# A change to a kernel

A Trainium2 kernel in raw Bass. Each change is traced through the code before it is run; then its result is given, and at the end why.

## The inputs

From the reference program:

~~~python
D_MODEL = 1024
BATCH = 1
SEQ = 512
DEPTH = 1
SSM_WIDTH = 512
SSM_GROUP = 16
SSM_GROUPS = SSM_WIDTH // SSM_GROUP
SSM_STATE = 64
DT_MIN = 0.001
DT_MAX = 0.1
N_HEADS = 8
N_KV_HEADS = 2
HEAD_DIM = 64
Q_PER_KV = N_HEADS // N_KV_HEADS
ATTN_WIDTH = N_HEADS * HEAD_DIM
KV_WIDTH = N_KV_HEADS * HEAD_DIM
WINDOW = 128
BLOCK = 128
SPLITS = (SSM_WIDTH,
          SSM_WIDTH + ATTN_WIDTH,
          SSM_WIDTH + ATTN_WIDTH + KV_WIDTH,
          SSM_WIDTH + ATTN_WIDTH + 2 * KV_WIDTH,
          SSM_WIDTH + ATTN_WIDTH + 2 * KV_WIDTH + D_MODEL)
IN_COLS = SSM_WIDTH + ATTN_WIDTH + 2 * KV_WIDTH + 2 * D_MODEL
N_GROUPS = 4
EXPERTS_PER_GROUP = 4
N_EXPERTS = N_GROUPS * EXPERTS_PER_GROUP
TOP_K = 2
D_EXPERT = 256
EPS = 1e-6
NEG = -1e30
kernel_name = "hybrid_s5_swa_sink_hmoe"
~~~

The reference program's inputs, by name, type and shape:

~~~text
x: float32 [1, 512, 1024]
norm_mix: float32 [1, 1024]
w_in: float32 [1, 1024, 3328]
ssm_lam_re: float32 [1, 32, 64]
ssm_lam_im: float32 [1, 32, 64]
ssm_log_dt: float32 [1, 32]
ssm_b_re: float32 [1, 32, 64, 16]
ssm_b_im: float32 [1, 32, 64, 16]
ssm_c_re: float32 [1, 32, 16, 64]
ssm_c_im: float32 [1, 32, 16, 64]
ssm_d: float32 [1, 512]
w_ssm_glu_val: float32 [1, 512, 1024]
w_ssm_glu_gate: float32 [1, 512, 1024]
q_norm: float32 [1, 64]
k_norm: float32 [1, 64]
attn_sinks: float32 [1, 8]
w_attn_up: float32 [1, 512, 1024]
w_out: float32 [1, 1024, 1024]
norm_ffn: float32 [1, 1024]
w_coarse: float32 [1, 1024, 4]
w_fine: float32 [1, 1024, 16]
w_expert_up: float32 [1, 16, 1024, 512]
w_expert_down: float32 [1, 16, 256, 1024]
~~~

## The kernel

This version passes the check below. Parts that the changes do not touch are left out, as marked.

~~~python
import math
from contextlib import ExitStack
import concourse.bass as bass
from concourse import mybir
F32 = mybir.dt.float32
F32R = mybir.dt.float32r
I32 = mybir.dt.int32
U32 = mybir.dt.uint32
ALU = mybir.AluOpType
ACT = mybir.ActivationFunctionType
AX_X = mybir.AxisListType.X
P = 128
EPS = 1e-6
MAGIC = 1.5 * 2.0 ** 23
TWO_PI_HIGH = 6.28125
TWO_PI_LOW = 2.0 * math.pi - TWO_PI_HIGH
HIDE = 1e30
GELU_IN = math.sqrt(2.0 / math.pi)
GELU_CUBE = 0.044715
def hybrid_layer(nc, x, norm_mix, w_in, lam_re, lam_im, log_dt, b_re, b_im, c_re, c_im, d_skip,
                 w_glu_val, w_glu_gate, q_norm, k_norm, sinks, w_attn_up, w_out, norm_ffn,
                 w_coarse, w_fine, w_up, w_down, out):
    SEQ, D = x.shape[1], x.shape[2]
    DC = D // P
    TT = SEQ // P
    SSM_W = d_skip.shape[1]
    CT_ = SSM_W // P
    GROUPS, STATE = lam_re.shape[1], lam_re.shape[2]
    GCH = b_re.shape[3]
    ST = GROUPS * STATE // P
    SPC = ST // CT_
    SUB = 4
    CH = SEQ // SUB
    TCH = 2 * GCH
    HEADS, HD = sinks.shape[1], q_norm.shape[1]
    KVH = 2
    QPK = HEADS // KVH
    AW = HEADS * HD
    KW = KVH * HD
    NG = w_coarse.shape[2]
    NE = w_fine.shape[2]
    EPG = NE // NG
    DE = w_down.shape[2]
    UP_N = 2 * DE
    CAP = P
    MORE = SEQ // CAP - 1
    LISTS = [0, 2, NE // 2, NE]
    NQ = TT * KVH
    assert CH == P and TCH * SUB == P and SPC * TCH == P and HD * 2 == P and UP_N == 512
    h2_rows = nc.dram_tensor("h2_rows", [SEQ, D], F32, kind="Internal").ap()
    out_rows = out[0]
    with ExitStack() as ctx:
        def sb(name, shape, dt=F32):
            return ctx.enter_context(nc.sbuf_tensor(name, shape, dt))
        def sem(name):
            return ctx.enter_context(nc.semaphore(name))
        SLOT = DC * 512
        DOWN = 2 * D
        SSM_FLOATS = 2 * 512 + 2 * 512 + 2 * SPC * (SUB + 1) * TCH + 512 + 2 * 512 + 2 * 512 + 2 * 512 + 6 * 512
        PIECE = DC * 256
        sizes = dict(raw=2 * PIECE, pair=4 * PIECE, ht=2 * SLOT, uz=CT_ * 512, qy=4 * 512, gs=SLOT, ga=SLOT, u4=ST * CH,
                     att=3 * 1024, v=TT * KW, kt=KVH * SEQ, rot=4 * SPC * CH // 2, ssm=max(SSM_FLOATS, 4 * DOWN + 6 * 256))
        arena_at = (nc.sbuf_base + 31) // 32 * 32
        front = ("raw", "pair", "ht")
        n_front = sum(sizes[name] for name in front)
# ... lines 66 to 70 left out
        def part(name, start, size, /, **dims):
            o = at[name] + start
            v = arenas[0][:, o:o + size] if name in front else arenas[1][:, o - n_front:o - n_front + size]
            if dims:
                v = v.rearrange("row (%s) -> row %s" % (" ".join(dims), " ".join(dims)),
                                **{k: d for k, d in list(dims.items())[1:]})
            return v
        def rounded(name, where, start, shape):
            return nc.alloc_sbuf_tensor_at(name, shape, F32R, offset=arena_at + 4 * (at[where] + start))
        raw = [part("raw", s * PIECE, PIECE) for s in range(2)]
        places = [("pair", 0), ("pair", 2 * PIECE), ("ht", 0), ("ht", 2 * PIECE)]
# ... lines 82 to 110 left out
        def R(i):
            return part("att", i * P, P)[0:ST, :]
        o = 0
        ssm = {}
# ... lines 115 to 118 left out
        def spart(name, start=0, size=None, /, **dims):
            return part("ssm", ssm[name][0] + start, size or ssm[name][1], **dims)
        Bre, Bim = (spart(n, s=ST, c=TCH) for n in ("Bre", "Bim"))
        Cre, Cim = (spart(n, s=ST, c=TCH) for n in ("Cre", "Cim"))
        NCL = SPC * (SUB + 1) * TCH
# ... lines 124 to 139 left out
        act_e = [part("ssm", 4 * DOWN + 1024 + 256 * i, 256) for i in range(2)]
        pick = [rounded(f"pick{i}", "rot", 512 * i, [P, TT, CAP])[:] for i in range(2)]
        ident = sb("ident", [P, P])
        before = sb("before", [P, P])
        ones = sb("ones", [P, P])
        slot_no = sb("slot_no", [P, CAP])
        neg_dist = sb("neg_dist", [P, 2 * P], F32R)
        dist_raw = part("rot", 0, 2 * P)
# ... lines 148 to 177 left out
        rs_ = sb("rs_", [P, 16, TT])
        tg = rounded("tg", "att", 1024, [P, NE, TT, 4])
        pos = sb("pos", [P, NE, TT])
        cnt = sb("cnt", [P, NE])
        flag_f = sb("flag_f", [P, 1])
# ... lines 183 to 187 left out
        def bank(name):
            return ctx.enter_context(nc.psum_tensor(name, [P, 512], F32))
        pj = [bank("pj0"), bank("pj1")]
        tp = [bank("tp0"), bank("tp1")]
        sc = [bank("sc0"), bank("sc1")]
        mb = [bank("m0"), bank("m1")]
        const_ready = sem("const_ready")
# ... lines 195 to 234 left out
        dve_chain, pool_chain = sem("dve_chain"), sem("pool_chain")
        pick_done, idx_full, idx_done = (sem(n) for n in ("pick_done", "idx_full", "idx_done"))
        gathered = [sem("gathered0"), sem("gathered1")]
        x2_stored, y_added = sem("x2_stored"), sem("y_added")
# ... lines 239 to 255 left out
        for i in range(2 * DC + 1):
# ... lines 257 to 264 left out
            if i % 2 == 0 and i >= 2:
                pj_order += [("av", i // 2 - 1)]
        n_pj, n_tp = len(pj_order), len(tp_order)
        def uses(order, key):
            n = order.index(key)
            return n, n % 2, n // 2
        KV0 = SSM_W + AW
        G0 = KV0 + 2 * KW
# ... lines 273 to 275 left out
        NP = len(pieces)
        P_U, P_QKV, P_G, P_M, P_OUT = 0, 2, 5, 5 + DC, 5 + 2 * DC
        NOUT = NP - P_OUT
        SPLITS = {0: P_QKV + 2, TT + 1: P_G}
        on_pool = [n for n in range(NP) if n == 0 or P_G < n < P_M]
        on_dve = [n for n in range(NP) if n not in on_pool]
        def split_place(n):
            if P_QKV < n < P_G:
                return 4 + n - P_QKV - 1
            return n % 2 if n < P_OUT + 2 else 2 + n % 2
        slots = [places[split_place(P_OUT + e)] for e in range(4)] + [("uz", 0)]
        NU = len(slots)
        ring = [part(name, o, SLOT) for name, o in slots]
        up_low = [rounded(f"up_low{s}", name, o, [P, SLOT]) for s, (name, o) in enumerate(slots)]
        def piece_size(n):
            return 3 * 512 if pieces[n][0] == "merge" else PIECE
        def piece_used(eng, n):
            if n < P_QKV:
                eng.wait_ge(pj_full, pj_order.index(("u", 2 * n + 1)) + 1)
            elif n < P_G:
                eng.wait_ge(pj_full, pj_order.index(("qkv", TT - 1 if n == P_QKV else 2 * TT - 1)) + 1)
            elif n < P_M:
                eng.wait_ge(pj_full, pj_order.index(("gate", 2 * (n - P_G) + 1)) + 1)
            elif n < P_OUT:
                eng.wait_ge(mg_full, 3 * (n - P_M + 1))
            else:
                eng.wait_ge(pj_full, n_pj + NOUT * (TT - 1) + (n - P_OUT) // 2 * 2 + 2)
        def low_ready(eng, n):
            if n in on_pool:
                eng.wait_ge(low_done_p, on_pool.index(n) + 1)
            else:
                eng.wait_ge(low_done_v, on_dve.index(n) + 1)
        def piece_loads(n):
            return sum(16 * (3 if pieces[j][0] == "merge" else 1) for j in range(n % 2, n + 1, 2))
        def split_high(n):
            nc.scalar.wait_ge(raw_loaded[n % 2], piece_loads(n))
            if n >= P_OUT + 2:
                piece_used(nc.scalar, P_OUT - 1)
            elif P_QKV < n < P_G:
                nc.scalar.wait_ge(tp_full, tp_order.index(("ct", 1)) + 1)
            elif n >= 2:
                piece_used(nc.scalar, n - 4 if P_G <= n < P_G + 2 else n - 2)
            z = piece_size(n)
            nc.scalar.activation(w_high[split_place(n)][:, 0:z], raw[n % 2][:, 0:z], ACT.Copy).then_inc(high_done, 1)
        def split_low(eng, n):
            eng.wait_ge(high_done, n + 1)
            z = piece_size(n)
            s = split_place(n)
            eng.tensor_tensor(w_low[s][:, 0:z], raw[n % 2][:, 0:z], w_high[s][:, 0:z].bitcast(F32), ALU.subtract
                              ).then_inc(low_done_p if n in on_pool else low_done_v, 1)
        def half(h):
            return slice(h * SLOT // 2, (h + 1) * SLOT // 2)
        def piece_w(n, /, **dims):
            z = piece_size(n)
            pat = "p (%s) -> p %s" % (" ".join(dims), " ".join(dims))
            return [w[split_place(n)][:, 0:z].rearrange(pat, **dims) for w in (w_high, w_low)]
        def zy_parts(dst):
            early = slice(0, SEQ - P)
            return [(dst[:, 0:CT_ - 1, :], zT[:, 0:CT_ - 1, :]), (dst[:, CT_:, early], qT[:, :, early]),
                    (dst[:, CT_:, SEQ - P:], qT[:, :, SEQ - P:]), (dst[:, CT_ - 1, :], zT[:, CT_ - 1, :])]
        def merge_banks(m):
            return [pj[0], sc[0], mb[0]] if m % 2 == 0 else [pj[1], sc[1], mb[1]]
        def merge_tmp(m):
            return part("att", (m % 2) * 1536, 1536, f=3, t=SEQ)
        def bc(v, shape):
            return v.broadcast_to(shape)
        block = ctx.enter_context(nc.Block())
        ctx.enter_context(nc.allow_non_contiguous_dma(reason="small parameters"))
        @block.sync
        def _(sp):
            for t in range(TT):
                sp.dma_start(x_in[:, t, :], x[0, t * P:(t + 1) * P, :]).then_inc(x_loaded[t], 16)
            def load_piece(n):
                kind, c0 = pieces[n]
                if n >= 2:
                    low_ready(sp, n - 2)
                done = raw_loaded[n % 2]
                if kind == "merge":
                    v = raw[n % 2][:, 0:1536].rearrange("p (f k n) -> p f k n", f=3, k=4)
                    for f, w in enumerate((w_glu_gate, w_glu_val, w_attn_up)):
                        sp.dma_start(v[:, f], w[0, :, c0:c0 + P].rearrange("(k p) n -> p k n", p=P)).then_inc(done, 16)
                else:
                    w = w_in if kind == "in" else w_out
                    sp.dma_start(raw[n % 2].rearrange("p (k n) -> p k n", k=DC),
                                 w[0, :, c0:c0 + 256].rearrange("(k p) n -> p k n", p=P)).then_inc(done, 16)
            load_piece(0)
            load_piece(1)
# ... lines 363 to 391 left out
            def load_up(e):
                sp.dma_start(ring[e % NU].rearrange("p (k n) -> p k n", k=DC),
                             w_up[0, e].rearrange("(k p) n -> p k n", p=P)).then_inc(ring_loaded[e % NU], 16)
# ... lines 395 to 420 left out
        def _(g):
            n_pool = [0]
            def link(ins):
                n_pool[0] += 1
                ins.then_inc(pool_chain, 1)
                g.wait_ge(pool_chain, n_pool[0])
# ... lines 427 to 433 left out
            def inverse_root(dst, src, width, ready, n, done):
                g.wait_ge(ready, n)
                g.tensor_tensor(dst, src, half_col[:, 0:width], ALU.pow).then_inc(done, 1)
# ... lines 437 to 440 left out
            g.affine_select(out=before[:], in_=ones[:], compare_op=ALU.is_gt, fill=0.0, base=0,
                            pattern=[[1, P]], channel_multiplier=-1).then_inc(const_ready, 1)
            g.iota(slot_no[:], pattern=[[1, CAP]], base=0, channel_multiplier=0,
                   allow_small_or_imprecise_dtypes=True).then_inc(const_ready, 1)
            g.iota(tok_id[:], pattern=[[P, TT]], base=0, channel_multiplier=1,
# ... lines 446 to 457 left out
            def rotations(c):
# ... lines 459 to 466 left out
                while m < CH // 2:
# ... lines 468 to 475 left out
                    w = m - 1
                    er, ei = (bc(v[:, :, m:m + 1], [P, SPC, w]) for v in (Ec, Es))
                    ar, ai = Ec[:, :, 1:m], Es[:, :, 1:m]
                    tq = et[:, :, :, 0:w]
# ... lines 480 to 488 left out
            for j in range(2 * TT):
                H = KVH if j < TT else HEADS
# ... lines 491 to 498 left out
            def gather(e):
                if e >= 2:
                    g.wait_ge(xt_full, 2 * (e - 1))
                g.indirect_dma_start(xg[e % 2], None, h2_rows,
                                     bass.IndirectOffsetOnAxis(idx_all[:, e:e + 1], 0)).then_inc(gathered[e % 2], 16)
            def add_rows(e):
                g.wait_ge(y_scaled, 2 * (e + 1))
                if e:
                    g.wait_ge(y_added, 16 * e)
                g.indirect_dma_start(out_rows, bass.IndirectOffsetOnAxis(idx_all[:, e:e + 1], 0), y_out[e % 2], None,
                                     compute_op=ALU.add).then_inc(y_added, 16)
            for t in range(TT):
                g.wait_ge(h2_stored[t], 16)
            for e in range(NE):
                if e == 5:
                    g.wait_ge(x2_stored, 16 * TT)
                if e >= 5:
                    add_rows(e - 5)
                if e in LISTS:
                    g.wait_ge(idx_done, LISTS.index(e) + 1)
                gather(e)
            for e in range(NE - 5, NE):
# ... lines 521 to 535 left out
        def _(act):
# ... lines 537 to 571 left out
            for j in range(2 * TT):
                n, b, _ = uses(pj_order, ("qkv", j))
                W = KW if j < TT else AW
# ... lines 575 to 585 left out
            def high_zy(n, ready, count):
                act.wait_ge(ready, count)
                dst, src = zy_parts(h_high)[n]
                act.activation(dst, src, ACT.Copy).then_inc(zy_high, 1)
            for i in range(2 * DC + 1):
# ... lines 591 to 635 left out
                if i % 2 == 0 and i < 2 * DC:
                    a = i // 2
                    W = 2 * P if a >= KVH else P
# ... lines 639 to 646 left out
                if i % 2 == 0 and i < 2 * DC:
                    a = i // 2
                    W = 2 * P if a >= KVH else P
# ... lines 650 to 676 left out
            def merged_high(m):
                act.wait_ge(merged_done, m + 1)
                act.activation(m_high[:, m, :], merge_tmp(m)[:, 1, :], ACT.Copy).then_inc(m_high_done, 1)
# ... lines 680 to 701 left out
            def high_up(e, h):
                if h == 0:
                    act.wait_ge(ring_loaded[e % NU], 16 * (e // NU + 1))
                    if e >= 2:
                        act.wait_ge(up_full, e - 1)
                act.activation(up_high[e % 2][:, half(h)], ring[e % NU][:, half(h)], ACT.Copy).then_inc(up_high_done, 1)
            def high_rows(e):
                for f in range(2):
                    act.wait_ge(xt_full, e * 2 + (f + 1))
                    act.activation(xt_high[e % 2][:, 4 * f:4 * f + 4, :], tp[f][:].rearrange("p (k n) -> p k n", k=4),
                                   ACT.Copy).then_inc(xt_high_done, 1)
            def turned_act(e):
                act.wait_ge(at_full, e + 1)
                act.activation(actT[e % 2], sc[1][:, 0:2 * P].rearrange("p (k n) -> p k n", k=2), ACT.Copy).then_inc(at_done, 1)
            def rows_out(e):
                b = e % 2
                if e >= 2:
                    act.wait_ge(y_added, 16 * (e - 1))
                act.wait_ge(dn_full, e + 1)
                for h in range(2):
                    act.activation(y_out[b][:, h * 512:(h + 1) * 512], mb[h][:], ACT.Copy,
                                   scale=gate_all[:, e:e + 1]).then_inc(y_scaled, 1)
# ... lines 724 to 750 left out
            with act.If(over > 0):
                act.wait_ge(y_added, 16 * NE)
                with act.Fori(0, MORE) as j:
                    with act.Fori(0, NE) as e:
                        act.wait_ge(o_up, j * NE + e + 1)
                        act.activation(th_e[0], pj[0][:, 0:DE], ACT.Tanh, scale=0.5).then_inc(o_th, 1)
                        act.wait_ge(o_at, j * NE + e + 1)
                        act.activation(actT[0], sc[1][:, 0:2 * P].rearrange("p (k n) -> p k n", k=2), ACT.Copy).then_inc(o_atd, 1)
                        act.wait_ge(o_dn, j * NE + e + 2)
                        for h in range(2):
# ... lines 761 to 764 left out
        def _(v):
            n_dve = [0]
            def mark(ins):
                n_dve[0] += 1
                ins.then_inc(dve_chain, 1)
            def settle():
                v.wait_ge(dve_chain, n_dve[0])
            def link(ins):
                mark(ins)
                settle()
            tt, ts, stt = v.tensor_tensor, v.tensor_scalar, v.scalar_tensor_tensor
            def scale_tile(t):
                v.wait_ge(rstd_done, t + 1)
                stt(xn[:, t, :], x_in[:, t, :], rstd[:, t:t + 1], mix_gain, ALU.mult, ALU.mult).then_inc(xn_done, 1)
            def norm2(t):
                if t == 0:
                    v.wait_ge(ffn_gain_loaded, 16)
                    for n in range(NP - 2, NP):
                        low_ready(v, n)
                if t >= 2:
                    v.wait_ge(h2_scaled, t - 1)
                    v.wait_ge(tp_full, n_tp + 2 * (t - 1))
                v.wait_ge(x2_done, NOUT * (t + 1))
                tt(xg[t % 2], x2[:, t, :], ffn_gain, ALU.mult).then_inc(n2_done, 1)
                v.wait_ge(sq_done, TT + t + 1)
                mean_var(ssq[:, TT + t:TT + t + 1], D)
            def norm2_turned(t):
                if t >= 2:
                    v.wait_ge(lg_full, t - 1)
                for f in range(2):
                    v.wait_ge(tp_full, n_tp + 2 * t + f + 1)
                    v.tensor_copy(xgT[t % 2][:, 4 * f:4 * f + 4, :], tp[f][:].rearrange("p (k n) -> p k n", k=4)
                                  ).then_inc(h2T_done, 1)
            def mean_var(dst, n):
                ts(dst, dst, 1.0 / n, EPS, ALU.mult, ALU.add).then_inc(var_done, 1)
# ... lines 800 to 812 left out
            def turned_low(n):
                t, f = n // 2, n % 2
                _, b, _ = uses(tp_order, ("h", t, f))
                v.wait_ge(h_high_done, n + 1)
                hs = (slice(None), slice(4 * f, 4 * f + 4), slice(t * P, (t + 1) * P))
                tt(h_low[hs], tp[b][:].rearrange("p (k n) -> p k n", k=4), h_high[hs].bitcast(F32), ALU.subtract
                   ).then_inc(tp_free[b], 1)
# ... lines 820 to 870 left out
            def cmul(dst, a, b_, tmp):
                mark(tt(tmp(0), a[0], b_[0], ALU.mult))
                mark(tt(tmp(1), a[1], b_[1], ALU.mult))
                mark(tt(tmp(2), a[0], b_[1], ALU.mult))
                mark(tt(tmp(3), a[1], b_[0], ALU.mult))
                settle()
                mark(tt(dst[0], tmp(0), tmp(1), ALU.subtract))
                mark(tt(dst[1], tmp(2), tmp(3), ALU.add))
                settle()
# ... lines 880 to 917 left out
            def qk_variance(j):
                H = KVH if j < TT else HEADS
                v.wait_ge(qk_evac, j + 1)
                link(v.tensor_reduce(qss[:, j, 0:H], qk_sq[j % 2][:, 0:H, :], AX_X, ALU.add))
                ts(qss[:, j, 0:H], qss[:, j, 0:H], 1.0 / HD, EPS, ALU.mult, ALU.add).then_inc(qk_var, 1)
# ... lines 923 to 935 left out
            def qk_turned(j):
                n, b, used = uses(tp_order, ("qkt", j))
                v.wait_ge(tp_full, n + 1)
                t = j % TT
                nh = KVH if j < TT else HEADS // 2
                src = tp[b][:, 0:nh * P].rearrange("p (h n) -> p h n", h=nh)
                if j < TT:
                    v.tensor_copy(kT[:, :, t * P:(t + 1) * P], src).then_inc(tp_free[b], 1)
                else:
                    ts(qT[:, :, t * P:(t + 1) * P], src, qg[:, 2:3], None, ALU.mult).then_inc(tp_free[b], 1)
                v.wait_ge(tp_free[b], used + 1)
                v.sem_inc(qT_done, 1)
            def input_weights(c):
                s0 = slice(c * SPC, (c + 1) * SPC)
                if c:
                    v.wait_ge(tp_full, uses(tp_order, ("w", c - 1, 1))[0] + 1)
                br, bi = Bre[:, s0], Bim[:, s0]
                mark(v.tensor_copy(w1[:, 0, :, SUB - 1, :], br))
                mark(v.tensor_copy(w1[:, 1, :, SUB - 1, :], bi))
                J = SUB - 1
                a, b_ = (bc(pw_down[:, f, :, s0].rearrange("p j (s o) -> p s j o", o=1), [P, SPC, J, TCH]) for f in range(2))
                cmul((w1[:, 0, :, 0:J, :], w1[:, 1, :, 0:J, :]), (steps(br, J), steps(bi, J)), (a, b_), lambda k: lt(k, J))
                v.sem_inc(w1_done, 1)
            def steps(w, n):
                return bc(w.rearrange("p s (o c) -> p s o c", o=1), [P, SPC, n, TCH])
            def lt(k, n):
                m = tb[k + 1] if k < 3 else weight_tmp
                return m.rearrange("p s (j c) -> p s j c", j=SUB)[:, :, 0:n, :]
            def output_weights(c):
                s0 = slice(c * SPC, (c + 1) * SPC)
# ... lines 966 to 969 left out
                mark(v.tensor_copy(CLim[:, :, 0, :], cn))
                a, b_ = (bc(pw[:, f, 1:, s0].rearrange("p j (s o) -> p s j o", o=1), [P, SPC, SUB, TCH]) for f in range(2))
                cr, cn = steps(cr, SUB), steps(cn, SUB)
                t = [lt(k, SUB) for k in range(4)]
# ... lines 974 to 982 left out
            def score_max(a):
                blk, kv = a // KVH, a % KVH
                W = 2 * P if blk else P
                v.wait_ge(sc_full, a + 1)
                st = lambda i: smx[:, a % 2, i, :]
                for b in range(2):
                    mark(v.tensor_reduce(smx[:, a % 2, 0, b::2], sc[b][:].rearrange("p (h k) -> p h k", h=2)[:, :, 0:W],
                                         AX_X, ALU.max))
                settle()
# ... lines 992 to 995 left out
            def softmax_sum(a):
                st = lambda i: smx[:, a % 2, i, :]
                v.wait_ge(exp_done, (QPK + 1) * (a + 1))
                link(tt(st(4), st(4), st(3), ALU.add))
                v.reciprocal(st(5), st(4)).then_inc(sum_ready, 1)
            def scan_tile(c):
# ... lines 1002 to 1005 left out
                X, Y = (mb[i][:].rearrange("p (q n) -> p q n", q=SPC) for i in range(2))
# ... lines 1007 to 1015 left out
                for q in range(SPC):
                    dec = bc(prm[:, 4, c * SPC + q:c * SPC + q + 1], [P, CH])
                    mark(v.tensor_tensor_scan(tb[1][:, q, :], dec, tb[0][:, q, :], 0.0, ALU.mult, ALU.add))
                    mark(v.tensor_tensor_scan(tb[3][:, q, :], dec, tb[2][:, q, :], 0.0, ALU.mult, ALU.add))
                settle()
                L = slice(0, CH - 1)
# ... lines 1022 to 1035 left out
            def low_zy(n):
                v.wait_ge(zy_high, n + 1)
                dst, src = zy_parts(h_low)[n]
                tt(dst, src, zy_parts(h_high)[n][0].bitcast(F32), ALU.subtract).then_inc(zy_low, 1)
# ... lines 1040 to 1089 left out
            def merged_low(m):
                v.wait_ge(m_high_done, m + 1)
                mark(tt(m_low[:, m, :], merge_tmp(m)[:, 1, :], m_high[:, m, :].bitcast(F32), ALU.subtract))
                settle()
                v.sem_inc(m_low_done, 1)
            v.wait_ge(gates_done, 2 * DC)
            for m in range(DC):
                G, V, A = merge_banks(m)
# ... lines 1098 to 1111 left out
            for t in range(TT):
                if t:
                    norm2(t - 1)
                for p_ in range(NOUT):
# ... lines 1116 to 1119 left out
                    if t == 0:
                        v.wait_ge(pj_full, n_pj + n + 1)
                        got = pj[n % 2][:, 0:256]
                    else:
                        v.wait_ge(pj_full, n_pj + NOUT * t + p_ // 2 * 2 + 2)
                        got = pj[p_ // 2][:, (1 - p_ % 2) * 256:(2 - p_ % 2) * 256]
                    stt(xs, got, 0.5, xs, ALU.mult, ALU.add).then_inc(x2_done, 1)
                    if t and p_ == NOUT // 2 - 1:
                        norm2_turned(t - 1)
# ... lines 1129 to 1131 left out
            for n in (0, 3):
                mark(v.tensor_copy(tg[:, :, :, n], bc(tok_id[:, :].rearrange("p (o t) -> p o t", o=1), [P, NE, TT])))
            mark(v.memset(rt[:, 7, 0:1, :], 0.0))
            v.wait_ge(lg_full, TT)
            v.wait_ge(rstd_done, 2 * TT)
            for t in range(TT):
                mark(ts(lg[:, t, :], sc[0][:, t * (NG + NE):(t + 1) * (NG + NE)], rstd[:, TT + t:TT + t + 1], None, ALU.mult))
            settle()
            r = lambda i, n=NE: rt[:, i, :, 0:n]
            s_ = lambda i: rs_[:, i, :]
            col = lambda i: s_(i).rearrange("p (t o) -> p t o", o=1)
            rev = lambda n: bc(e_rev[:, NE - n:NE].rearrange("p (o n) -> p o n", o=1), [P, TT, n])
            def first_max(dst, src, top, n):
                link(tt(r(11, n), src, bc(col(top), [P, TT, n]), ALU.is_equal))
                link(tt(r(11, n), r(11, n), rev(n), ALU.mult))
                link(v.tensor_reduce(s_(15), r(11, n), AX_X, ALU.max))
                link(tt(dst, r(11, n), bc(col(15), [P, TT, n]), ALU.is_equal))
            coarse, fine = lg[:, :, 0:NG], lg[:, :, NG:NG + NE]
            link(v.tensor_reduce(s_(0), coarse, AX_X, ALU.max))
            tt(r(0, NG), coarse, bc(col(0), [P, TT, NG]), ALU.subtract).then_inc(r_dve, 1)
            v.wait_ge(const_ready, 10)
            first_max(r(1, NG), coarse, 0, NG)
            link(ts(r(1, NG), r(1, NG), HIDE, -HIDE, ALU.mult, ALU.add))
            link(tt(r(2).rearrange("p t (g e) -> p t g e", g=NG), fine.rearrange("p t (g e) -> p t g e", g=NG),
                    bc(r(1, NG).rearrange("p t (g o) -> p t g o", o=1), [P, TT, NG, EPG]), ALU.add))
            link(v.tensor_reduce(s_(1), r(2), AX_X, ALU.max))
            first_max(r(3), r(2), 1, NE)
# ... lines 1159 to 1174 left out
            link(tt(s_(10), s_(9), s_(6), ALU.mult))
            link(tt(r(8), r(3), bc(col(9), [P, TT, NE]), ALU.mult))
            link(tt(r(9), r(5), bc(col(10), [P, TT, NE]), ALU.mult))
            ev = lambda w: w.rearrange("p t e -> p e t")
            link(tt(r(8), r(8), r(9), ALU.add))
            link(v.tensor_copy(tg[:, :, :, 1], ev(r(8))))
            mark(tt(tg[:, :, :, 2], ev(r(8)), tg[:, :, :, 1].bitcast(F32), ALU.subtract))
            settle()
            v.wait_ge(lg_full, TT + 1)
            link(v.tensor_copy(r(10), sc[0][:, 0:TT * NE].rearrange("p (t e) -> p t e", t=TT)))
            mark(ts(r(7), r(6), -1.0, 1.0, ALU.mult, ALU.add))
            v.wait_ge(lg_full, TT + 2)
            count = bc(mb[0][:, 0:NE].rearrange("p (o e) -> p o e", o=1), [P, TT, NE])
            link(tt(r(8), bc(tok_id[:].rearrange("p (t o) -> p t o", o=1), [P, TT, NE]), count, ALU.add))
            link(stt(r(8), r(10), -2.0, r(8), ALU.mult, ALU.add))
            link(tt(r(8), r(8), r(7), ALU.mult))
            tt(pos[:].rearrange("p e t -> p t e"), r(10), r(8), ALU.add).then_inc(route_done, 1)
            v.wait_ge(route_done, 1)
            def fill_lists(k):
                lo, hi = LISTS[k], LISTS[k + 1]
                for e in range(lo, hi):
                    if e >= 2:
                        v.wait_ge(idx_full, e - 1)
                    tt(pick[e % 2], bc(slot_no[:].rearrange("p (o n) -> p o n", o=1), [P, TT, CAP]),
                       bc(pos[:, e, :].rearrange("p (t o) -> p t o", o=1), [P, TT, CAP]), ALU.is_equal).then_inc(pick_done, 1)
                v.wait_ge(idx_full, hi)
                c0 = 128 + 64 * (k // 2)
                got = sc[k % 2][:, c0:c0 + 4 * (hi - lo)].rearrange("p (e n) -> p e n", n=4)
                v.tensor_copy(idx_all[:, lo:hi], got[:, :, 0])
                v.tensor_reduce(gate_all[:, lo:hi], got[:, :, 1:3], AX_X, ALU.add).then_inc(idx_done, 1)
            fill_lists(0)
            fill_lists(1)
            v.wait_ge(lg_full, TT + 2)
            link(v.tensor_reduce(flag_f[:], mb[0][:, 0:NE], AX_X, ALU.max))
            v.tensor_scalar(flag[0:1, 0:1], flag_f[0:1, 0:1], float(CAP), None, ALU.is_gt).then_inc(flag_done, 1)
            def low_rows(e):
                for f in range(2):
                    v.wait_ge(xt_high_done, e * 2 + (f + 1))
                    fs = (slice(None), slice(4 * f, 4 * f + 4), slice(None))
                    tt(xt_low[e % 2][fs], tp[f][:].rearrange("p (k n) -> p k n", k=4), xt_high[e % 2][fs].bitcast(F32),
                       ALU.subtract).then_inc(xt_done, 1)
            def low_up(e, h):
                v.wait_ge(up_high_done, e * 2 + (h + 1))
                tt(up_low[e % NU][:, half(h)], ring[e % NU][:, half(h)], up_high[e % 2][:, half(h)].bitcast(F32), ALU.subtract
                   ).then_inc(up_low_done, 1)
            def swiglu(e):
                b = e % 2
                v.wait_ge(th_done, e + 1)
                stt(a1_e[b], th_e[b], 1.0, pj[b][:, 0:DE], ALU.add, ALU.mult).then_inc(act_done, 1)
                v.wait_ge(act_done, e * 2 + 1)
                stt(act_e[b], a1_e[b], 0.5, pj[b][:, DE:UP_N], ALU.mult, ALU.mult).then_inc(act_done, 1)
            low_rows(0)
            low_up(0, 0)
            low_up(0, 1)
            for e in range(NE):
                if e == 3:
                    fill_lists(2)
                if e + 1 < NE:
                    low_up(e + 1, 0)
                    low_up(e + 1, 1)
                    low_rows(e + 1)
                swiglu(e)
            over = v.value_load(flag[0:1, 0:1], min_val=0, max_val=1)
            with v.If(over > 0):
                v.wait_ge(y_added, 16 * NE)
                with v.Fori(0, MORE) as j:
                    ts(pos[:], pos[:], float(-CAP), None, ALU.add).then_inc(o_pos, 1)
                    v.wait_ge(o_pos, j + 1)
                    v.sem_inc(gather_turn, 1)
                    with v.Fori(0, NE) as e:
                        tt(pick[0], bc(slot_no[:].rearrange("p (o n) -> p o n", o=1), [P, TT, CAP]),
                           bc(pos[:, bass.ds(e, 1), :].rearrange("p e (t o) -> p (e t) o", o=1), [P, TT, CAP]),
                           ALU.is_equal).then_inc(o_pick, 1)
                        v.wait_ge(o_idxf, j * NE + e + 1)
                        v.tensor_copy(idx[:, 0:1], sc[0][:, 128:129])
                        v.tensor_reduce(gate[:, 0:1], sc[0][:, 129:131], AX_X, ALU.add).then_inc(o_idx, 1)
                        v.wait_ge(o_xt, j * NE + e + 1)
                        for f in range(2):
# ... lines 1253 to 1260 left out
        def _(pe):
            def fill(order, frees, key):
                n, b, used = uses(order, key)
                if used:
                    pe.wait_ge(frees[b], used)
                return b
            pe.wait_ge(const_ready, 3)
            for t in range(TT):
# ... lines 1269 to 1274 left out
            def product(dst, terms, first=True, last=True):
                for i, ((sh, sl), (mh, ml)) in enumerate(terms):
                    pe.matmul(dst, sh, mh, start=first and i == 0, stop=False)
                    pe.matmul(dst, sh, ml, start=False, stop=False)
                    ins = pe.matmul(dst, sl, mh, start=False, stop=last and i == len(terms) - 1)
                return ins
            def piece_ready(n):
                pe.wait_ge(high_done, n + 1)
                low_ready(pe, n)
# ... lines 1284 to 1287 left out
            for c in range(CT_):
# ... lines 1289 to 1291 left out
                b = fill(pj_order, pj_free, ("u", c))
                c0 = c % 2 * P
                product(pj[b][:], [(both(w, k, slice(c0, c0 + P)), both(h_hl, k, slice(None))) for k in range(DC)]
                        ).then_inc(pj_full, 1)
                if c == 0:
# ... lines 1297 to 1308 left out
            def turn_qk(j):
                pe.wait_ge(qk_norm, j + 1)
                b = fill(tp_order, tp_free, ("qkt", j))
                for k in range(KVH if j < TT else HEADS // 2):
                    ins = pe.transpose(tp[b][:, k * P:(k + 1) * P],
                                       qk_nrm[j % 2][:, 2 * k:2 * k + 2, :].rearrange("p h d -> p (h d)"), ident[:])
                ins.then_inc(tp_full, 1)
# ... lines 1316 to 1332 left out
            def scores(a):
                blk, kv = a // KVH, a % KVH
                W = 2 * P if blk else P
# ... lines 1336 to 1341 left out
                for h in range(QPK):
                    hh = kv * QPK + h
                    ps = slice((hh % 2) * HD, (hh % 2) * HD + HD)
                    dst = sc[h % 2][:, (h // 2) * 2 * P:(h // 2) * 2 * P + W]
                    pe.matmul(dst, slope_eye[:, hh, :], neg_dist[:, 2 * P - W:], start=True, stop=False)
                    ins = pe.matmul(dst, qT[ps, hh // 2, t0:t0 + P], kT[ps, kv, t0 + P - W:t0 + P], start=False, stop=True)
                ins.then_inc(sc_full, 1)
            def turn_probs(a):
                blk = a // KVH
                pe.wait_ge(p_done, QPK * (a + 1))
                for f in range(2 if blk else 1):
                    b = fill(tp_order, tp_free, ("pt", a, f))
                    for h in range(QPK):
                        ins = pe.transpose(tp[b][:, h * P:(h + 1) * P], probs[a % 2][:, h, f * P:(f + 1) * P], ident[:])
                    ins.then_inc(tp_full, 1)
# ... lines 1357 to 1371 left out
            def turn_input_weights(c):
                pe.wait_ge(w1_done, c + 1)
                for f in range(2):
                    b = fill(tp_order, tp_free, ("w", c, f))
                    for q in range(SPC):
                        ins = pe.transpose(tp[b][:, q * P:(q + 1) * P], w1[:, f, q].rearrange("p i c -> p (i c)"), ident[:])
                    ins.then_inc(tp_full, 1)
            def own_inputs(c):
                pe.wait_ge(cl_done, c + 1)
                b = fill(tp_order, tp_free, ("k", c))
                for q in range(SPC):
                    s = c * SPC + q
                    dst = tp[b][0:TCH, q * P:(q + 1) * P]
                    pe.matmul(dst, Bre[:, s, :], CLre[:, q, 0:SUB, :], start=True, stop=False)
                    ins = pe.matmul(dst, Bim[:, s, :], CLim[:, q, 0:SUB, :], start=False, stop=True)
                ins.then_inc(tp_full, 1)
            def chunk_inputs(c):
                pe.wait_ge(w1T_done, 2 * (c + 1))
                pe.wait_ge(u4_loaded, 16 * SUB * SPC)
                if c:
                    pe.wait_ge(yv_done, c)
                    pe.wait_ge(y_evac, c)
                for q in range(SPC):
                    for f in range(2):
                        ins = pe.matmul(mb[f][:, q * P:(q + 1) * P], w1T[:, f, q, :], u4[:, c * SPC + q, :], start=True, stop=True)
                ins.then_inc(bu_full, 1)
            def chunk_outputs(c):
                pe.wait_ge(S_done, c + 1)
                pe.wait_ge(toep_done, SUB * (c + 1))
                yb = mb[0][:].rearrange("p (j c) -> p j c", j=SUB)
                for q in range(SPC):
                    dst = yb[:, :, q * TCH:(q + 1) * TCH]
                    pe.matmul(dst, u4[:, c * SPC + q, :], toep[:, q, :], start=q == 0, stop=False, skip_group_check=True)
                for q in range(SPC):
                    dst = yb[:, :, q * TCH:(q + 1) * TCH]
                    pe.matmul(dst, Sre[:, q, :], CLre[:, q, 1:, :], start=False, stop=False, skip_group_check=True)
                    ins = pe.matmul(dst, Sim[:, q, :], CLim[:, q, 1:, :], start=False, stop=q == SPC - 1, skip_group_check=True)
                ins.then_inc(y_full, 1)
            def turn_outputs(c):
                pe.wait_ge(y_evac, c + 1)
                yt = tb[0].rearrange("p q n -> p (q n)")
                for j in range(SUB):
                    ins = pe.transpose(mb[1][:, j * P:(j + 1) * P], yt[:, j * P:(j + 1) * P], ident[:])
                ins.then_inc(z_full, 1)
            for i in range(2 * DC + 1):
                if i < 2 * DC:
# ... lines 1418 to 1420 left out
                    b = fill(pj_order, pj_free, ("gate", i))
                    c0 = i % 2 * P
                    product(pj[b][:], [(both(w, k, slice(c0, c0 + P)), both(h_hl, k, slice(None))) for k in range(DC)]
                            ).then_inc(pj_full, 1)
                if i == 0:
# ... lines 1426 to 1445 left out
            for m in range(DC):
# ... lines 1447 to 1450 left out
                G, V, A = merge_banks(m)
# ... lines 1452 to 1462 left out
            def turn_norm2(t):
                pe.wait_ge(n2_done, t + 1)
                if t:
                    pe.wait_ge(h2T_done, 2 * t)
                else:
                    for b in range(2):
                        pe.wait_ge(tp_free[b], (n_tp + 1 - b) // 2)
                for f in range(2):
                    for k in range(4):
                        ins = pe.transpose(tp[f][:, k * P:(k + 1) * P], xg[t % 2][:, (4 * f + k) * P:(4 * f + k + 1) * P], ident[:])
                    ins.then_inc(tp_full, 1)
            def router(t):
                pe.wait_ge(h2T_done, 2 * (t + 1))
                for k in range(DC):
                    ins = pe.matmul(sc[0][:, t * (NG + NE):(t + 1) * (NG + NE)], xgT[t % 2][:, k, :], rw[:, k, :],
                                    start=k == 0, stop=k == DC - 1)
                ins.then_inc(lg_full, 1)
# ... lines 1480 to 1500 left out
                    if t and p_ == NOUT // 2 - 1:
                        turn_norm2(t - 1)
                    if t and p_ == NOUT - 1:
                        router(t - 1)
            turn_norm2(TT - 1)
            router(TT - 1)
            pe.wait_ge(r_pe, 1)
            pe.wait_ge(const_ready, 10)
            flat = lambda i: rt[:, i].rearrange("p t e -> p (t e)")
            pe.matmul(sc[0][:, 0:TT * NE], before[:], flat(6), start=True, stop=False)
            pe.matmul(sc[0][:, 0:TT * NE], ones[:], flat(7), start=False, stop=True).then_inc(lg_full, 1)
            pe.matmul(mb[0][:, 0:NE], ones[:], cnt[:], start=True, stop=True).then_inc(lg_full, 1)
            pe.wait_ge(route_done, 1)
            def place_lists(lo, hi):
                for e in range(lo, hi):
                    place_list(e)
            def place_list(e):
                k = sum(e >= lo for lo in LISTS[1:])
                c0 = 128 + 64 * (k // 2) + 4 * (e - LISTS[k])
                pe.wait_ge(pick_done, e + 1)
                for t in range(TT):
                    ins = pe.matmul(sc[k % 2][:, c0:c0 + 4], pick[e % 2][:, t, :], tg[:, e, t, :], start=t == 0, stop=t == TT - 1)
                ins.then_inc(idx_full, 1)
            def turn_rows(e):
                pe.wait_ge(gathered[e % 2], 16 * (e // 2 + 1))
                for f in range(2):
                    if e:
                        pe.wait_ge(xt_done, e * 2 + (f - 1))
                    for k in range(4):
                        ins = pe.transpose(tp[f][:, k * P:(k + 1) * P], xg[e % 2][:, (4 * f + k) * P:(4 * f + k + 1) * P], ident[:])
                    ins.then_inc(xt_full, 1)
            def up(e):
                pe.wait_ge(xt_done, (e + 1) * 2)
                if e >= 2:
                    pe.wait_ge(act_done, e * 2 - 2)
                w = [x[:].rearrange("p (k n) -> p k n", k=DC) for x in (up_high[e % 2], up_low[e % NU])]
                for h in range(2):
                    pe.wait_ge(up_low_done, e * 2 + (h + 1))
                    for k in range(h * DC // 2, (h + 1) * DC // 2):
                        xs, ws = both((xt_high[e % 2], xt_low[e % 2]), k), both(w, k)
                        pe.matmul(pj[e % 2][:], xs[0], ws[0], start=k == 0, stop=False)
                        pe.matmul(pj[e % 2][:], xs[0], ws[1], start=False, stop=False)
                        ins = pe.matmul(pj[e % 2][:], xs[1], ws[0], start=False, stop=k == DC - 1)
                ins.then_inc(up_full, 1)
            def turn_act(e):
                pe.wait_ge(act_done, (e + 1) * 2)
                if e:
                    pe.wait_ge(at_done, e)
                for k in range(2):
                    ins = pe.transpose(sc[1][:, k * P:(k + 1) * P], act_e[e % 2][:, k * P:(k + 1) * P], ident[:])
                ins.then_inc(at_full, 1)
            def down_(e):
                pe.wait_ge(at_done, e + 1)
                pe.wait_ge(down_loaded[e % 4], 16 * (e // 4 + 1))
                if e:
                    pe.wait_ge(y_scaled, e * 2)
                for h in range(2):
                    for k in range(2):
                        ins = pe.matmul(mb[h][:], actT[e % 2][:, k, :], down[e % 4][:, k, h * 512:(h + 1) * 512], start=k == 0, stop=k == 1)
                ins.then_inc(dn_full, 1)
            place_lists(0, LISTS[2])
            turn_rows(0)
            for e in range(NE):
                up(e)
                if e == 3:
                    pe.wait_ge(idx_done, 2)
                    place_lists(LISTS[2], NE)
                if e:
                    turn_act(e - 1)
                if e + 1 < NE:
                    turn_rows(e + 1)
                if e:
                    down_(e - 1)
            turn_act(NE - 1)
            down_(NE - 1)
            pe.wait_ge(dn_full, NE)
            pe.sem_inc(o_dn, 1)
            pe.wait_ge(flag_done, 1)
            over = pe.value_load(flag[0:1, 0:1], min_val=0, max_val=1)
            with pe.If(over > 0):
                w = ring[0].rearrange("p (k n) -> p k n", k=DC)
                with pe.Fori(0, MORE) as j:
                    with pe.Fori(0, NE) as e:
                        b = j * NE + e
                        pe.wait_ge(o_pick, b + 1)
                        for t in range(TT):
                            ins = pe.matmul(sc[0][:, 128:132], pick[0][:, t, :],
                                            tg[:, bass.ds(e, 1), t, :].rearrange("p e n -> p (e n)"), start=t == 0, stop=t == TT - 1)
                        ins.then_inc(o_idxf, 1)
                        pe.wait_ge(o_gath, (b + 1) * 16)
# ... lines 1591 to 1599 left out
                        for k in range(2):
                            ins = pe.transpose(sc[1][:, k * P:(k + 1) * P], act_e[0][:, k * P:(k + 1) * P], ident[:])
                        ins.then_inc(o_at, 1)
                        pe.wait_ge(o_atd, b + 1)
# ... lines 1604 to 1607 left out
_INS = ['x', 'norm_mix', 'w_in', 'ssm_lam_re', 'ssm_lam_im', 'ssm_log_dt', 'ssm_b_re', 'ssm_b_im', 'ssm_c_re',
        'ssm_c_im', 'ssm_d', 'w_ssm_glu_val', 'w_ssm_glu_gate', 'q_norm', 'k_norm', 'attn_sinks', 'w_attn_up',
        'w_out', 'norm_ffn', 'w_coarse', 'w_fine', 'w_expert_up', 'w_expert_down']
_OUTS = [((1, 512, 1024), 'float32')]
def kernel(**inputs):
# ... lines 1613 to 1618 left out
    for name in _INS:
        a = _np.ascontiguousarray(inputs[name])
        arrays[f"in_{name}_dram"] = a
        args.append(nc.dram_tensor(f"in_{name}_dram", a.shape, _mybir.dt.from_np(a.dtype), kind="ExternalInput").ap())
    for i, (shape, dtype) in enumerate(_OUTS):
        dt = _mybir.dt.from_np(_np.dtype(dtype))
        args.append(nc.dram_tensor(f"out_{i}_dram", shape, dt, kind="ExternalOutput").ap())
    hybrid_layer(nc, *args)
    r = _run(nc, [arrays], core_ids=[0])
    got = tuple(r.results[0][f"out_{i}_dram"] for i in range(len(_OUTS)))
    return got[0]
~~~

## The check

Each version is built for the chip and then run in the instruction-level simulator with its race detector on. The run must end, and the outputs must be finite and agree with the reference within bounds. A version can fail by a data race, a semaphore race, a deadlock, NaN or inf, wrong values, a read of memory that it has not written, or a refusal by the build. The simulator fills memory that was never written with NaN and refuses most reads of bytes that still belong to an earlier tile.

## Change 1, to the kernel above

~~~diff
--- before.py
+++ after.py
@@ -44,7 +44,7 @@
     UP_N = 2 * DE
     CAP = P
     MORE = SEQ // CAP - 1
-    LISTS = [0, 2, NE // 2, NE]
+    LISTS = [0, 2] + list(range(NE // 2, NE + 1, 2))
     NQ = TT * KVH
     assert CH == P and TCH * SUB == P and SPC * TCH == P and HD * 2 == P and UP_N == 512
     h2_rows = nc.dram_tensor("h2_rows", [SEQ, D], F32, kind="Internal").ap()
@@ -323,6 +323,9 @@
             s = split_place(n)
             eng.tensor_tensor(w_low[s][:, 0:z], raw[n % 2][:, 0:z], w_high[s][:, 0:z].bitcast(F32), ALU.subtract
                               ).then_inc(low_done_p if n in on_pool else low_done_v, 1)
+        LAST_LISTS = len(LISTS) - 3
+        def list_at(k):
+            return 128 if k < 2 else 192 + 8 * k
         def half(h):
             return slice(h * SLOT // 2, (h + 1) * SLOT // 2)
         def piece_w(n, /, **dims):
@@ -1191,15 +1194,19 @@
             tt(pos[:].rearrange("p e t -> p t e"), r(10), r(8), ALU.add).then_inc(route_done, 1)
             v.wait_ge(route_done, 1)
             def fill_lists(k):
+                for e in range(LISTS[k], LISTS[k + 1]):
+                    pick_list(e)
+                read_lists(k)
+            def pick_list(e):
+                if e >= 2:
+                    v.wait_ge(idx_full, e - 1)
+                tt(pick[e % 2], bc(slot_no[:].rearrange("p (o n) -> p o n", o=1), [P, TT, CAP]),
+                   bc(pos[:, e, :].rearrange("p (t o) -> p t o", o=1), [P, TT, CAP]), ALU.is_equal).then_inc(pick_done, 1)
+            def read_lists(k):
                 lo, hi = LISTS[k], LISTS[k + 1]
-                for e in range(lo, hi):
-                    if e >= 2:
-                        v.wait_ge(idx_full, e - 1)
-                    tt(pick[e % 2], bc(slot_no[:].rearrange("p (o n) -> p o n", o=1), [P, TT, CAP]),
-                       bc(pos[:, e, :].rearrange("p (t o) -> p t o", o=1), [P, TT, CAP]), ALU.is_equal).then_inc(pick_done, 1)
                 v.wait_ge(idx_full, hi)
-                c0 = 128 + 64 * (k // 2)
-                got = sc[k % 2][:, c0:c0 + 4 * (hi - lo)].rearrange("p (e n) -> p e n", n=4)
+                c0 = list_at(k)
+                got = sc[int(k == 1)][:, c0:c0 + 4 * (hi - lo)].rearrange("p (e n) -> p e n", n=4)
                 v.tensor_copy(idx_all[:, lo:hi], got[:, :, 0])
                 v.tensor_reduce(gate_all[:, lo:hi], got[:, :, 1:3], AX_X, ALU.add).then_inc(idx_done, 1)
             fill_lists(0)
@@ -1227,8 +1234,11 @@
             low_up(0, 0)
             low_up(0, 1)
             for e in range(NE):
-                if e == 3:
-                    fill_lists(2)
+                if 1 <= e <= LAST_LISTS:
+                    for n in range(LISTS[e + 1], LISTS[e + 2]):
+                        pick_list(n)
+                if 2 <= e <= LAST_LISTS + 1:
+                    read_lists(e)
                 if e + 1 < NE:
                     low_up(e + 1, 0)
                     low_up(e + 1, 1)
@@ -1516,10 +1526,10 @@
                     place_list(e)
             def place_list(e):
                 k = sum(e >= lo for lo in LISTS[1:])
-                c0 = 128 + 64 * (k // 2) + 4 * (e - LISTS[k])
+                c0 = list_at(k) + 4 * (e - LISTS[k])
                 pe.wait_ge(pick_done, e + 1)
                 for t in range(TT):
-                    ins = pe.matmul(sc[k % 2][:, c0:c0 + 4], pick[e % 2][:, t, :], tg[:, e, t, :], start=t == 0, stop=t == TT - 1)
+                    ins = pe.matmul(sc[int(k == 1)][:, c0:c0 + 4], pick[e % 2][:, t, :], tg[:, e, t, :], start=t == 0, stop=t == TT - 1)
                 ins.then_inc(idx_full, 1)
             def turn_rows(e):
                 pe.wait_ge(gathered[e % 2], 16 * (e // 2 + 1))
@@ -1562,9 +1572,9 @@
             turn_rows(0)
             for e in range(NE):
                 up(e)
-                if e == 3:
-                    pe.wait_ge(idx_done, 2)
-                    place_lists(LISTS[2], NE)
+                if 1 <= e <= LAST_LISTS:
+                    pe.wait_ge(idx_done, e + 1)
+                    place_lists(LISTS[e + 1], LISTS[e + 2])
                 if e:
                     turn_act(e - 1)
                 if e + 1 < NE:
~~~

### Trace

1. Hunks in order.
 - `LISTS` becomes `[0, 2] + list(range(8, 17, 2))` = [0, 2, 8, 10, 12, 14, 16], so six lists, k = 0..5.
 - `LAST_LISTS` = 7 - 3 = 4; `list_at(k)` gives a column in an `sc` bank.
 - DVE: `fill_lists` is split into `pick_list(e)` (`pick`, `idx_full`, `pick_done`) and `read_lists(k)` (`sc`, `idx_all`, `gate_all`, `idx_done`).
 - DVE expert loop: the single `fill_lists(2)` at e == 3 becomes picks at e = 1..4 and reads at e = 2..5.
 - PE `place_list`: new column and bank selection.
 - PE expert loop: placement at e = 1..4 behind `idx_done`.

2. Do writer and reader agree on each list's bank and columns? In `place_list`, `k = sum(e >= lo for lo in LISTS[1:])`: e = 0 gives 0, e = 2 and e = 7 give 1, e = 8 gives 2, e = 9 gives 2, e = 10 gives 3, e = 15 gives 5. `list_at` yields 128, 128, 208, 216, 224, 232. Lists 2 to 5 hold two experts, 8 columns each: 208..216, 216..224, 224..232, 232..240, without overlap. List 0 takes 128..136 of `sc[0]`; list 1 takes 128..152 of `sc[1]` through `int(k == 1)`. `read_lists` uses the same two expressions with `4 * (hi - lo)` columns. All stay under 512 fp32, so each matmul remains in one bank. Expert 15 lands at 236..240 and is read as the second entry of `got`. The addresses agree.

3. Can one list's `start=t == 0` damage another? Per the Trainium skill's PSUM page, such a matmul clears the written bits of the whole bank on the quadrants it writes, but not data. Each expert's four-matmul group runs to its end before the next begins on PE, so no open group loses its bits, and completed columns keep their data until DVE reads them.

4. Does `pick_list` overwrite a pick that PE still reads? `place_list(e)` raises `idx_full` to e + 1. `pick_list(e)` needs place e - 2, hence `v.wait_ge(idx_full, e - 1)`. First new one: pick 8 waits for 7, place 6 finished, buffer 0. Middle: pick 11 waits for 10, place 9 finished, buffer 1. Last: pick 15 waits for 14, place 13 finished. PE waits `pick_done` 9, 12 and 16 before places 8, 11 and 15; only DVE increments it, in order. Both directions are closed.

5. Is a PSUM bank conflict possible on `sc[0]`, now that reads and placements alternate?
 - PE e = 1: `pe.wait_ge(idx_done, e + 1)` = 2, so lists 0 and 1 have been read; places 8 and 9 take `idx_full` to 10.
 - DVE e = 2: picks 10 and 11 wait for 9 and 10, then `read_lists(2)` waits `idx_full` 10 and raises `idx_done` to 3.
 - PE e = 2: waits `idx_done` 3 before place 10. Place 10 has its pick earlier, but cannot start until the read of the same bank has finished.
 - e = 3: DVE picks 12 and 13 (waits 11, 12), reads list 3 at 12, `idx_done` 4; PE waits 4.
 - e = 4: picks 14 and 15 (13, 14), reads list 4 at 14, `idx_done` 5; PE waits 5, places 14 and 15, `idx_full` 16.
 - e = 5: DVE reads list 5 at 16, `idx_done` 6. PE makes no `sc[0]` access at e = 5 or later in the main loop.

 The increment sits on the `tensor_reduce`; the `tensor_copy` of the same bank precedes it. The skill calls the VectorE queue strict FIFO, and its VectorE page says the next op does not start until the pipe is empty for held instructions only. Does the increment also cover the copy? For bank occupancy, the reduce reads the same bank on the same engine's in-order datapath after the copy has streamed its input, so its completion follows the copy's read of the bank.

6. Does that increment cover the copy's write to `idx_all`, which `gather` reads? The copy moves two elements per partition and the later reduce streams four from the same PSUM bank in one in-order pipeline, so the reduce's last output leaves after the copy's. For list 0, printed as unchanged, the shape was already two entries; only the number of such pairs grows.

7. Does `sc[1]` suffer from moved accesses? `turn_act(0)` at PE e = 1 writes columns 0..256, over list 1. It waits `act_done` 2, raised by `swiglu(0)`, which DVE issues after `fill_lists(1)`; PE additionally has `idx_done` >= 2 just above. Old lists 2 never used `sc[1]`, nor do new ones.

8. Does any new wait close a cycle? PE's order at e is `up(e)`, place, `turn_act(e - 1)`, `turn_rows(e + 1)`, `down_(e - 1)`. DVE's is picks, read, `low_up(e + 1)`, `low_rows(e + 1)`, `swiglu(e)`.
 - PE e = 1: `up(1)` needs `xt_done` 4 and `up_low_done` 4 from DVE e = 0. Places 8 and 9 need picks at the very start of DVE e = 1, whose waits, `idx_full` 7 and 8, were met by `place_lists(0, LISTS[2])` with `LISTS[2]` = 8.
 - DVE e = 1 then needs `turn_rows(2)` through ACT for `low_rows(2)`; PE issues it after placing. This is forward progress.
 - DVE e = 2 needs `idx_full` up to 10, all from PE e = 1, which needs `swiglu(0)` for `turn_act(0)` at most.
 - PE e = 4 needs `idx_done` 5 from the start of DVE e = 4, which needs `idx_full` 14 from PE e = 3. DVE e = 5 needs 16 from PE e = 4.

 Each edge goes to an earlier round, or to the start of DVE's same round, so the chain descends.

9. Does Pool gather with the right indices? `if e in LISTS: g.wait_ge(idx_done, LISTS.index(e) + 1)` gives e = 0: 1, 2: 2, 8: 3, 10: 4, 12: 5, 14: 6. The six reads raise exactly 6. Could Pool starve DVE? Before `gather(8)` it performs `add_rows(3)`, needing `y_scaled` 8; `gather(5)` to `gather(7)` use columns read in list 1. DVE's reads at e = 2..5 need only rows up to 5, whose gathers precede any `idx_done` wait above 2 on Pool. `gather(5)` additionally needs `add_rows(0)`, that is `down_(0)` at PE e = 1. No cycle appears.

10. Is `gate_all` ready for `rows_out(e)`? For e = 14 it waits `dn_full` 15, behind `gathered`, behind `idx_done` 6, which follows the gate reduce. `add_rows` reads `idx_all` on Pool after its own wait. Ordered by that chain.

11. Are `pos`, `tg` and `pick[0]` safe in the overflow branch? All picks precede `ts(pos[:], ...)` on DVE, which first waits `y_added` 256; that implies all sixteen lists were placed and gathered. PE's later `sc[0]` writes at 128 wait `o_pick`, after `read_lists(5)` on DVE. The remaining ACT loop and part of Pool's overflow code are left out, so any further use of `idx_done` there stays unjudged.

12. Names: `pick_list` and `read_lists` exist before `fill_lists(0)` is called. The loop variable `n` feeds only `pick_list`; `r` and `rev` bind their own. Operands and engines are of the same kinds as before: DVE reads PSUM and writes SBUF, PE writes PSUM.

13. Weighing: no fault was followed to failure. The riskiest new access is place 10 (then 12 and 14) into `sc[0]` while DVE reads the preceding list from that bank; `pe.wait_ge(idx_done, e + 1)` closes it with matching counts 3, 4 and 5. The forecast is that the version passes, with residual doubt on the left-out lines.

Verdict before the run: it passes the check (chance of passing: 92 in 100).

### Result

The version passed the check.

## Why change 1 passed

A near version failed with a data race:

~~~text
PsumBankConflict: PSUM bank conflict (core 0): PE WRITE(sc0) and the earlier DVE READ(sc0) both use PSUM bank 4, partitions 0-31, and nothing orders them: the earlier instruction is DVE instruction #531 and engine PE is only synchronized with DVE instructions through #528.
Prior Instruction I-2864 : DVE TensorReduce out=[dt.float32@gate_all_set+8:[[16, 128], [1, 2]]] in=[dt.float32@sc0_set+209:[[512, 128], [4, 2], [1, 2]]] op=AluOpType.add axis=AxisListType.X  update:S[idx_done]++1
[cut]
~~~

From that version to this one:

~~~diff
--- before.py
+++ after.py
@@ -1574,4 +1574,5 @@
                 up(e)
                 if 1 <= e <= LAST_LISTS:
+                    pe.wait_ge(idx_done, e + 1)
                     place_lists(LISTS[e + 1], LISTS[e + 2])
                 if e:
~~~

The place where this could most easily have broken is `sc[0]`. Placements for lists 2 to 5 now alternate with reads of the same bank, although their columns are disjoint (208, 216, 224, 232). The message and the skill's PSUM page both set the rule: two engines on one bank and quadrant must be ordered, whatever the columns.

At e = 2 DVE issues picks 10 and 11, then `read_lists(2)`. `pick_done` lets PE start place 10 after pick 10 alone, while list 2 is still to be read. The added `pe.wait_ge(idx_done, e + 1)` asks for 3, which only the reduce of list 2 supplies. At e = 3 and 4 it asks for 4 and 5.

The near version lacks that one line. Its message names the DVE reduce into `gate_all_set+8` from `sc0_set+209`, which is list 2, as #531, and says PE is synchronized only through #528. That fits pick 10, 11, the copy and the reduce as #528 to #531, so the PE write is likely place 10. At e = 1 the near version is covered anyway: `up(1)` waits `xt_done` 4, which DVE raises after the reads of lists 0 and 1.

The earlier kernel needed only `pe.wait_ge(idx_done, 2)`, because it placed all of list 2 before reading it.

The trace in hindsight. The forecast was right, and step 5 decided it: it found the bank conflict risk on `sc[0]` and closed it with `idx_done` 3, 4 and 5; the near version's message confirms the risk for list 2, the case of the count 3.

Step 8's summary is false: "Each edge goes to an earlier round, or to the start of DVE's same round". DVE round e also waits on PE's same round: `swiglu(e)` on `up(e)` through `th_done`, and `low_rows(e + 1)` on `turn_rows(e + 1)` through `xt_high_done`. No cycle follows, because `pick_list` and `read_lists` come before both. The same step's "which needs `swiglu(0)` for `turn_act(0)` at most" is also too narrow: places 8 and 9 in PE e = 1 need picks 8 and 9 from DVE e = 1, which come after `swiglu(0)`, as the step's first bullet says.

Step 6 rested on a guess that the reduce's increment covers the copy's write to `idx_all`; the pass settles that for the simulator's checks, not for the chip. Step 11 left the unprinted overflow code open.

To carry over. When one batch of PSUM matmuls is split into batches that alternate with reads by another engine, check that each batch waits for the previous read of its bank, even where the columns are disjoint and another semaphore already orders the operands.
